# A change to a kernel

A Trainium2 kernel in raw Bass. Each change is traced through the code before it is run; then its result is given, and at the end why.

## The inputs

From the reference program:

~~~python
D_MODEL = 1024
BATCH = 1
SEQ = 512
DEPTH = 2
N_HEADS = 8
Q_LORA = 256
KV_LORA = 128
QK_NOPE = 64
QK_ROPE = 32
QK_DIM = QK_NOPE + QK_ROPE
V_DIM = 64
ATTN_WIDTH = N_HEADS * V_DIM
ROPE_THETA = 10000.0
Q_BLOCK = 128
D_SSM = 512
GROUP_CH = 16
N_GROUPS = D_SSM // GROUP_CH
STATE = 64
DT_MIN = 0.001
DT_MAX = 0.1
D_FF = ((8 * D_MODEL + 3 * 256 - 1) // (3 * 256)) * 256
IN_COLS = Q_LORA + KV_LORA + QK_ROPE + D_SSM + 2 * D_MODEL
EPS = 1e-6
kernel_name = "mla_s5_gated_hybrid_encoder"
_drawn_inputs = setup_inputs
def setup_inputs(seed: int = 0) -> dict:
    key = jax.random.key(seed)
    ks = jax.random.split(key, 32)
    def nrm(k, shape, fan_in):
        return jax.random.normal(k, shape, jnp.float32) * (fan_in ** -0.5)
    def gain(k, shape):
        return 1.0 + 0.02 * jax.random.normal(k, shape, jnp.float32)
    L = DEPTH
    n_idx = jnp.arange(STATE, dtype=jnp.float32)
    lam_re = -0.5 + 0.01 * jax.random.normal(ks[15], (L, 2, N_GROUPS, STATE), jnp.float32)
    lam_im = math.pi * n_idx + 0.01 * jax.random.normal(ks[16], (L, 2, N_GROUPS, STATE), jnp.float32)
    log_dt = jax.random.uniform(ks[17], (L, 2, N_GROUPS), jnp.float32,
                                minval=math.log(DT_MIN), maxval=math.log(DT_MAX))
    return {
        "x": jax.random.normal(ks[0], (BATCH, SEQ, D_MODEL), jnp.float32),
        "norm1_g": gain(ks[1], (L, D_MODEL)),
        "w_in": nrm(ks[2], (L, D_MODEL, IN_COLS), D_MODEL),
        "q_lat_g": gain(ks[3], (L, Q_LORA)),
        "w_uq": nrm(ks[4], (L, Q_LORA, N_HEADS * QK_DIM), Q_LORA),
        "kv_lat_g": gain(ks[5], (L, KV_LORA)),
        "w_uk": nrm(ks[6], (L, KV_LORA, N_HEADS * QK_NOPE), KV_LORA),
        "w_uv": nrm(ks[7], (L, KV_LORA, N_HEADS * V_DIM), KV_LORA),
        "q_norm_g": gain(ks[8], (L, QK_DIM)),
        "k_norm_g": gain(ks[9], (L, QK_DIM)),
        "w_attn_up": nrm(ks[10], (L, ATTN_WIDTH, D_MODEL), ATTN_WIDTH),
        "ssm_lam_re": lam_re,
        "ssm_lam_im": lam_im,
        "ssm_log_dt": log_dt,
        "ssm_b_re": nrm(ks[11], (L, 2, N_GROUPS, STATE, GROUP_CH), 2 * GROUP_CH),
        "ssm_b_im": nrm(ks[12], (L, 2, N_GROUPS, STATE, GROUP_CH), 2 * GROUP_CH),
        "ssm_c_re": nrm(ks[13], (L, 2, N_GROUPS, GROUP_CH, STATE), 2 * STATE),
        "ssm_c_im": nrm(ks[14], (L, 2, N_GROUPS, GROUP_CH, STATE), 2 * STATE),
        "ssm_d": jax.random.normal(ks[18], (L, D_SSM), jnp.float32),
        "w_glu": nrm(ks[19], (L, D_SSM, 2 * D_MODEL), D_SSM),
        "w_o": nrm(ks[20], (L, D_MODEL, D_MODEL), D_MODEL),
        "norm2_g": gain(ks[21], (L, D_MODEL)),
        "w_ffn_gate": nrm(ks[22], (L, D_MODEL, D_FF), D_MODEL),
        "w_ffn_up": nrm(ks[23], (L, D_MODEL, D_FF), D_MODEL),
        "w_ffn_down": nrm(ks[24], (L, D_FF, D_MODEL), D_FF),
    }
def setup_inputs(seed=0):
    import zlib
    import numpy as np
    out = dict(_drawn_inputs(seed))
    spreads = {}
    factors = {'norm1_g': 7.756,
     'q_lat_g': 8.0,
     'kv_lat_g': 8.0,
     'q_norm_g': 8.0,
     'k_norm_g': 8.0,
     'ssm_lam_re': 8.0,
     'ssm_b_re': 3.269,
     'ssm_b_im': 3.287,
     'ssm_c_re': 3.261,
     'ssm_c_im': 3.247,
     'norm2_g': 2.679}
    for name, (base, spread) in spreads.items():
        noise = np.random.default_rng([zlib.crc32(name.encode()), seed]).standard_normal(out[name].shape)
        drawn = base * np.exp(spread * noise) if base else spread * noise
        out[name] = jnp.asarray(drawn.astype(out[name].dtype))
    for name, factor in factors.items():
        out[name] = (out[name] * factor).astype(out[name].dtype)
    return out
~~~

## The kernel

This version passes the check below. Parts that the changes do not touch are left out, as marked.

~~~python
from contextlib import ExitStack
import numpy as np
import concourse.bass as bass
from concourse import mybir
ALU = mybir.AluOpType
ACT = mybir.ActivationFunctionType
AX = mybir.AxisListType
F32 = mybir.dt.float32
F32R = mybir.dt.float32r
P = 128
D_MODEL, SEQ, DEPTH = 1024, 512, 2
HEADS, QK, NOPE, ROPE, VD = 8, 96, 64, 32, 64
Q_LORA, KV_LORA = 256, 128
D_SSM, GCH, STATE = 512, 16, 64
D_FF = ((8 * D_MODEL + 3 * 256 - 1) // (3 * 256)) * 256
EPS = 1e-6
THETA = 10000.0
KT = D_MODEL // P
TT = SEQ // P
QC, LC = Q_LORA // P, (Q_LORA + KV_LORA) // P
LAT = Q_LORA + KV_LORA + ROPE
HALF = ROPE // 2
PAIRS = HEADS // 2
UNITS = 2 * TT
FB = D_FF // P
CHUNK = P // GCH
NCH = SEQ // CHUNK
BLOCKS = D_SSM // P
BG = P // GCH
PG = BG // 2
C8 = PG * 2
NPW = CHUNK + 1
KW = (2 * CHUNK - 1) * GCH
SPAD = NCH + 2
HC = D_MODEL // 2
S_U, S_LAT, S_GATE, S_ATT, S_UP, S_GLU, S_WO, S_FFN, S_DOWN = 0, 4, 8, 24, 28, 32, 40, 48, 92
SLABS = 116
RING = 4
STAGES = 2
AHEAD = 3
DOWN_SLABS = 12
C32 = BLOCKS * C8
PAR = 3 * C32 + 2 * C32 * GCH
DEEP = 3
QKV = 2 * (QK + NOPE + VD)
QKC = 2 * (QK + NOPE)
GCOLS = 2 * KT + LC
SM_SCALE = 1.0 / float(np.sqrt(QK))
MAGIC = 12582912.0
TWO_PI = 2 * np.pi
PI_A, PI_B = 6.28125, 0.00193500518798828125
PI_C = TWO_PI - PI_A - PI_B
PI_IN = 3.1415925
def build(nc, xT, stream, gcols, gqk, grows, dskip, params, cmat, rope, ident_in, out):
    with ExitStack() as ctx:
        def sem(name):
            return ctx.enter_context(nc.semaphore(name))
        def sb(name, shape, dt=F32):
            return ctx.enter_context(nc.sbuf_tensor(name, shape, dt))
        X = sb("X", [P, KT, SEQ])
# ... lines 61 to 69 left out
        ctab = sb("ctab", [P, 4, TT, HALF])
        dsk = sb("dsk", [GCH, DEPTH * BLOCKS * BG])
        csb = sb("csb", [P, 2, TT, HALF])
        SS = sb("SS", [P, SEQ])
        RS = sb("RS", [P, SEQ])
# ... lines 75 to 77 left out
        ast = sb("ast", [P, 2, TT * 2])
# ... lines 79 to 82 left out
        KD = sb("KD", [GCH, BG * GCH])
        KR = sb("KR", [P, TT, ROPE])
# ... lines 85 to 88 left out
        ARENA = 109 * 1024
        ctx.enter_context(nc.sbuf_tensor("arena", [P, ARENA // 4 + 8], F32))
        class Region:
            def __init__(self, at):
                self.at = at
            def take(self, name, shape, dt=F32):
                size = int(np.prod(shape[1:])) * 4
                size = (size + 31) // 32 * 32
                assert self.at + size <= ARENA, (name, self.at, size)
                t = nc.alloc_sbuf_tensor_at(name, shape, dt, offset=arena_at + self.at)
                self.at += size
                return t
        XGB = KT * SEQ * 4 * 2
# ... lines 102 to 114 left out
        LZ = r.take("LZ", [P, TT, LAT])
        U = r.take("U", [P, BG, NCH])
# ... lines 117 to 120 left out
        BB = r.take("BB", [P, 2, C32, GCH])
        BBb = r.take("BBb", [P, 2, C8, GCH])
        tmpp = r.take("tmpp", [P, 2, C8 // 2, P])
        BPI = r.take("BPI", [P, 2, C8, P])
# ... lines 125 to 128 left out
        CP = r.take("CP", [P, 2, C8, NPW * GCH])
        TR = r.take("TR", [P, 2, C8, NCH])
        decay = r.take("decay", [P, C8, NCH])
        S = r.take("S", [P, 2, C8, SPAD])
        Toep = r.take("Toep", [P, BG, P])
        Yb = r.take("Yb", [P, BG, NCH])
        r2 = Region(work_at)
        RV = r2.take("RV", [P, 2, C8 * NCH])
        RT = r2.take("RT", [P, 2, C8 * NCH])
        Kf = Region(work_at).take("Kf", [GCH, BG, KW])
        SC = Region(in_at).take("SC", [P, 2, C8 * NCH])
        r2 = Region(in_at)
# ... lines 141 to 144 left out
        r2 = Region(r.at - BG * NCH * 4 - BG * P * 4 - C8 * SPAD * 8 - C8 * NCH * 12)
# ... lines 146 to 149 left out
        rt = r.take("rt", [P, 4, TT, 2, HALF])
        latTh = r.take("latTh", [P, LC, SEQ], F32R)
        latTl = r.take("latTl", [P, LC, SEQ], F32R)
        QW = r.take("QW", [P, TT, 2, QK])
        KW_ = r.take("KW_", [P, TT, 2, QK])
        vh = r.take("vh", [P, TT, P], F32R)
        vl = r.take("vl", [P, TT, P], F32R)
# ... lines 157 to 161 left out
        oTh = r.take("oTh", [P, PAIRS, SEQ], F32R)
        r = Region(0)
        oTl = r.take("oTl", [P, PAIRS, SEQ], F32R)
        qkv = r.take("qkv", [P, TT, QKV])
# ... lines 166 to 178 left out
        u_scr = nc.dram_tensor("u_scr", [BLOCKS, P, CHUNK, NCH], F32).ap()
        y_scr = nc.dram_tensor("y_scr", [BLOCKS, P, CHUNK, NCH], F32).ap()
        ps = ctx.enter_context(nc.psum_tensor("ps", [P, 8, SEQ], F32))
# ... lines 182 to 218 left out
        k_ps = sem("k_ps")
        k_copied = sem("k_copied")
        k_ready = sem("k_ready")
        toep_loaded = sem("toep_loaded")
        v_ps = sem("v_ps")
        rot_done = sem("rot_done")
        s_ready = sem("s_ready")
        y_done = sem("y_done")
        y_copied = sem("y_copied")
        y_sent = sem("y_sent")
        y_loaded = sem("y_loaded")
        qkv_ps = sem("qkv_ps")
        qkv_copied = sem("qkv_copied")
        vh_ready = sem("vh_ready")
        v_ready = sem("v_ready")
        qk_sq = sem("qk_sq")
        qk_ss = sem("qk_ss")
        qk_rms = sem("qk_rms")
        qk_ready = sem("qk_ready")
        qkT_ps = sem("qkT_ps")
        qkTh_ready = sem("qkTh_ready")
        qkT_ready = sem("qkT_ready")
        score_ps = sem("score_ps")
        max_ready = sem("max_ready")
        exp_ready = sem("exp_ready")
        prob_ready = sem("prob_ready")
        pT_ps = sem("pT_ps")
        pTh_ready = sem("pTh_ready")
        pT_ready = sem("pT_ready")
        pv_done = sem("pv_done")
        oh_ready = sem("oh_ready")
        o_ready = sem("o_ready")
        up_free = sem("up_free")
        gelu_ready = sem("gelu_ready")
        gy_ready = sem("gy_ready")
        sig_ready = sem("sig_ready")
        mix_ready = sem("mix_ready")
# ... lines 256 to 263 left out
        hidl_ready = sem("hidl_ready")
        pool_entered = sem("pool_entered")
        entered = sem("entered")
        stored = sem("stored")
        TURN = ((0, 0), (2, 1), (1, 6), (3, 7))
        block = ctx.enter_context(nc.Block())
        @block.sync
        def _(sp):
            for k in range(KT):
                sp.dma_start(X[:, k, :], xT[k]).then_inc(x_loaded, 16)
                if k < STAGES:
                    sp.dma_start(stage[:, k, :], stream[k]).then_inc(staged[k], 16)
            with sp.Fori(1, DEPTH * SLABS // STAGES) as i:
                for s in range(STAGES):
                    sp.wait_ge(wl_ready, STAGES * i + (s + 1 - STAGES))
                    sp.dma_start(stage[:, s, :], stream[STAGES * i + s]).then_inc(staged[s], 16)
            sp.wait_ge(x_ready, KT * (DEPTH + 1))
            for k in range(KT):
                sp.dma_start(out[k], X[:, k, :]).then_inc(stored, 16)
            sp.wait_ge(stored, 16 * KT)
        @block.gpsimd
        def _(pool):
            pool.memset(ones[:], 1.0)
            pool.memset(eps[:], EPS)
            pool.drain().then_inc(const_set, 1)
            def remainder(n, s):
                pool.wait_ge(wh_ready, n + 1)
                pool.wait_ge(slab_done, n + 1)
                pool.tensor_tensor(wl[:, s, :], stage[:, s % STAGES, :], wh[:, s, :].bitcast(F32),
                                   ALU.subtract).then_inc(wl_ready, 1)
            with pool.Fori(0, DEPTH) as l:
                for n in range(S_GATE):
                    remainder(SLABS * l + n, n % RING)
                with pool.Fori(0, BLOCKS) as b:
                    for half in range(2):
                        if half == 0:
                            pool.wait_ge(pow_ready, l + 1)
                            pool.wait_ge(inT_ps, BLOCKS * l + b + 1)
                            pool.sem_inc(pool_entered, 1)
                        c0 = C8 // 2 * half
                        sh = [P, C8 // 2, CHUNK, GCH]
                        cols = bass.ds(C8 * b + c0, C8 // 2)
                        o = [BPI[:, r, c0:c0 + C8 // 2, :].rearrange("p c (s g) -> p c s g", g=GCH) for r in range(2)]
                        w = [pwi[:, r, cols, :][:, :, :, None].broadcast_to(sh) for r in range(2)]
                        a = [BB[:, r, cols, :][:, :, None, :].broadcast_to(sh) for r in range(2)]
                        t = [tmpp[:, r].rearrange("p c (s g) -> p c s g", g=GCH) for r in range(2)]
                        pool.tensor_tensor(o[0], a[0], w[0], ALU.mult)
                        pool.tensor_tensor(o[1], a[0], w[1], ALU.mult)
                        pool.tensor_tensor(t[0], a[1], w[1], ALU.mult)
                        pool.tensor_tensor(t[1], a[1], w[0], ALU.mult)
                        pool.drain()
                        pool.tensor_tensor(o[0], o[0], t[0], ALU.subtract)
                        pool.tensor_tensor(o[1], o[1], t[1], ALU.add).then_inc(bpi_ready, 1)
                        pool.drain()
                        for j in range(2):
                            remainder(SLABS * l + S_GATE + 4 * b + (2 * half + j), 2 * half + j)
                with pool.Fori(0, (SLABS - S_ATT) // RING) as i:
                    for s in range(RING):
                        remainder(SLABS * l + S_ATT + RING * i + s, s)
        @block.scalar
        def _(act):
            def copy(o, i, **kw):
                return act.activation(o, i, ACT.Copy, **kw)
            def split(l, n, j):
                act.wait_ge(staged[j % STAGES], 16 * (SLABS // STAGES * l + 1) + 8 * (n - j % STAGES))
                act.wait_ge(slab_done, SLABS * l + n + 1)
                copy(wh[:, j, :], stage[:, j % STAGES, :]).then_inc(wh_ready, 1)
            for src, dst in ((ident_in, ident[:]), (dskip, dsk[:]), (rope, csb[:].rearrange("p a t h -> p (a t h)"))):
                act.dma_start(dst, src).then_inc(const_loaded, 16)
            act.sem_inc(y_copied, 1)
            act.sem_inc(y_sent, 128)
            with act.Fori(0, DEPTH) as l:
                act.wait_ge(slab_done, RING + SLABS * l)
                act.dma_start(gcol[:], gcols[l]).then_inc(gain_loaded, 16)
                act.dma_start(gcol2[:], gqk[l]).then_inc(gain_loaded, 16)
                act.dma_start(grow[:].rearrange("p a q -> p (a q)"), grows[l]).then_inc(gain_loaded, 16)
                act.dma_start(par[:], params[l]).then_inc(par_loaded, 16)
# ... lines 341 to 364 left out
                for j in range(4):
                    if j:
                        split(l, S_U + AHEAD + j, (AHEAD + j) % RING)
                    act.wait_ge(u_taken, 4 * l + j + 1)
                    act.dma_start(u_scr[j], uT[:]).then_inc(u_sent, 16)
                for j in range(3):
                    split(l, S_LAT + AHEAD + j, (AHEAD + j) % RING)
                split(l, S_LAT + AHEAD + 3, (AHEAD + 3) % RING)
                act.wait_ge(slab_done, RING + SLABS * l + S_LAT + 4)
                act.wait_ge(rcol_ready, l + 1)
                for t in range(TT):
# ... lines 376 to 387 left out
                with act.Fori(0, BLOCKS) as b:
# ... lines 389 to 397 left out
                    for j in range(4):
                        split(l, S_GATE + AHEAD + 4 * b + j, (AHEAD + j) % RING)
                        if j == 2:
                            act.wait_ge(k_ps, BLOCKS * l + b + 1)
# ... lines 402 to 420 left out
                    for s in range(CHUNK):
                        act.dma_start(y_scr[b, :, s, :].rearrange("(g c) k -> c g k", c=GCH),
                                      Yb[s * GCH:(s + 1) * GCH, :, :]).then_inc(y_sent, 16)
                split(l, S_ATT + AHEAD, AHEAD)
                act.wait_ge(latT_ps, l + 1)
                for c in range(LC):
                    last = copy(latTh[:, c, :], ps[:, 5 + c, :], scale=gcol[:, 2 * KT + c:2 * KT + c + 1])
                last.then_inc(latTh_ready, 1)
                def raw(n, t):
                    act.wait_ge(qkv_ps, TT * n + t + 1)
                    copy(qkv[:, t, :], ps[:, 6 + t % 2, 0:QKV]).then_inc(qkv_copied, 1)
                def squares(n):
                    act.wait_ge(qkv_copied, TT * n + TT)
                    act.activation(qks[:], qkv[:, :, 0:QKC], ACT.Square).then_inc(qk_sq, 1)
                def root(n):
                    act.wait_ge(qk_ss, n + 1)
                    act.activation(ast[:], ast[:], ACT.Sqrt, bias=eps[:], scale=1.0 / QK).then_inc(qk_rms, 1)
                def turned(n):
                    for i, (c, bank) in enumerate(TURN):
                        act.wait_ge(qkT_ps, 4 * n + i + 1)
                        copy(qkTh[:, c, :], ps[0:QK, bank, :], scale=gcol2[:, c // 2:c // 2 + 1]).then_inc(qkTh_ready, 1)
                def units(hp, last):
                    n = PAIRS * l + hp
                    for u in range(UNITS + 2):
                        at = UNITS * n + u
                        if u < UNITS:
                            e, bank = u % DEEP, u % 2
                            act.wait_ge(max_ready, at + 1)
                            if u >= DEEP:
                                act.wait_ge(pT_ps, at - 2)
                            act.activation(prob[:, e, :], ps[:, bank, :], ACT.Exp, bias=nmx[:, e:e + 1],
                                           scale=SM_SCALE, accum_out=psm[:, e:e + 1]).then_inc(exp_ready, 1)
                        if u >= 2:
                            v = u - 2
                            act.wait_ge(pT_ps, at - 1)
                            if v >= 4 and v % 2 == 0:
                                act.wait_ge(pv_done, 4 * n + (v // 2 - 1))
                            copy(pTh[:, v // 2 % 2, :, v % 2 * P:(v % 2 + 1) * P],
                                 ps[:, 2 + v % 2, :].rearrange("p (t q) -> p t q", q=P)).then_inc(pTh_ready, 1)
                        if not last:
                            if 2 <= u < 2 + TT:
                                raw(n + 1, u - 2)
                            if u == 1 + TT:
                                squares(n + 1)
                            if u == 2 + TT:
                                root(n + 1)
                        elif u in (1, 3, 5):
                            split(l, S_UP + u // 2, u // 2)
                    if not last:
                        turned(n + 1)
                    act.wait_ge(pv_done, 4 * n + 4)
                    copy(oTh[0:VD, hp, :], ps[0:VD, 4, :])
                    copy(oTh[VD:P, hp, :], ps[VD:P, 5, :]).then_inc(oh_ready, 1)
                    if not last:
                        copy(vh[:], qkv[:, :, QKC:QKV]).then_inc(vh_ready, 1)
                for t in range(TT):
                    raw(PAIRS * l, t)
                squares(PAIRS * l)
                copy(vh[:], qkv[:, :, QKC:QKV]).then_inc(vh_ready, 1)
                root(PAIRS * l)
                turned(PAIRS * l)
                act.wait_ge(y_sent, 128 * (BLOCKS * l + BLOCKS + 1))
                with act.Fori(0, PAIRS - 1) as hp:
                    units(hp, False)
                units(PAIRS - 1, True)
                act.wait_ge(o_ready, PAIRS * l + PAIRS + 1)
                act.wait_ge(y_sent, 128 * (BLOCKS * l + BLOCKS + 1))
                act.dma_start(yT[:].rearrange("p b s k -> p b (s k)"),
                              y_scr.rearrange("b p s k -> p b (s k)")).then_inc(y_loaded, 16)
                for j in range(4):
                    split(l, S_UP + AHEAD + j, (AHEAD + j) % RING)
                    if j == 0:
                        act.wait_ge(y_loaded, 16 * l + 16)
                    if j >= 2:
                        act.wait_ge(gy_ready, BLOCKS * l + j - 1)
                    act.activation(gel[:, j % 2, :].rearrange("p (k s) -> p s k", s=CHUNK), yT[:, j, :, :],
                                   ACT.Gelu_apprx_tanh).then_inc(gelu_ready, 1)
                with act.Fori(0, KT // 4) as i:
                    for j in range(4):
                        m = 4 * i + j
                        split(l, S_GLU + AHEAD + m, (AHEAD + j) % RING)
                        act.wait_ge(slab_done, RING + SLABS * l + S_GLU + 1 + m)
                        act.wait_ge(mix_ready, KT * l + m + 1)
                        act.activation(sig[:, j % 2, :], ps[:, 5 + 2 * (j % 2), :], ACT.Sigmoid).then_inc(sig_ready, 1)
                with act.Fori(0, KT // 4) as i:
                    for j in range(4):
                        m = 4 * i + j
                        split(l, S_WO + AHEAD + m, (AHEAD + j) % RING)
                        act.wait_ge(xm_ready, KT * l + m + 5)
                        act.wait_ge(x2_ready, KT * l + m + 1)
# ... lines 511 to 513 left out
                act.activation(RS[:], ps[:, 0, :], ACT.Sqrt, bias=eps[:], scale=1.0 / D_MODEL).then_inc(rms_ready, 1)
                with act.Fori(0, FB // 2) as i:
                    for j in range(4):
                        split(l, S_FFN + AHEAD + 4 * i + j, (AHEAD + j) % RING)
                        if j % 2:
                            b = j // 2
# ... lines 520 to 522 left out
                            copy(hidh[:, 2 * i + b, :], hid[:, b, :]).then_inc(hidh_ready, 1)
                with act.Fori(0, 5) as i:
                    for j in range(4):
                        split(l, S_DOWN + AHEAD + 4 * i + j, (AHEAD + j) % RING)
                split(l, SLABS - 1, RING - 1)
        @block.vector
        def _(dve):
            tt, ts, stt, cp = dve.tensor_tensor, dve.tensor_scalar, dve.scalar_tensor_tensor, dve.tensor_copy
            MUL, ADD, SUB = ALU.mult, ALU.add, ALU.subtract
            def complex_product(o, a, b, t):
                tt(o[0], a[0], b[0], MUL)
                tt(o[1], a[0], b[1], MUL)
                tt(t[0], a[1], b[1], MUL)
                tt(t[1], a[1], b[0], MUL)
                dve.drain()
                tt(o[0], o[0], t[0], SUB)
                return tt(o[1], o[1], t[1], ADD)
# ... lines 540 to 543 left out
            with dve.Fori(0, DEPTH) as l:
                for k in range(KT):
# ... lines 546 to 549 left out
                    else:
                        tt(SS[:], SS[:], sq[:, k % 2, :], ADD).then_inc(xg_ready, 1)
                    dve.drain()
                f = lambda i, n=1: small[:, i, :] if n == 1 else small[:, i:i + n, :]
# ... lines 554 to 573 left out
                dve.drain()
                ts(f(5, 2), f(5, 2), TWO_PI / 4, None, ADD).then_inc(ang_ready, 1)
                dve.wait_ge(rms_ready, 2 * l + 1)
                dve.reciprocal(RS[:], RS[:]).then_inc(rs_ready, 1)
                dve.drain()
                for j in range(4):
                    dve.wait_ge(slab_done, RING + SLABS * l + S_U + j + 1)
                    if j:
                        dve.wait_ge(u_sent, 64 * l + 16 * j)
# ... lines 583 to 644 left out
                def gate(b, j):
                    dve.wait_ge(slab_done, RING + SLABS * l + S_GATE + 4 * b + (j + 1))
                    tt(gates[:, 4 * b + j, :], ps[:, j % 2, :], RS[:], MUL).then_inc(gate_free, 1)
                with dve.Fori(0, BLOCKS) as b:
# ... lines 649 to 668 left out
                    a = [Call[:, bass.ds(b, 1), r, :].rearrange("p o (c g) -> p (o c) g", g=GCH)[:, :, None, :]
                         .broadcast_to(sh) for r in range(2)]
                    t = [work[:, r, :].rearrange("p (c s g) -> p c s g", s=NPW, g=GCH) for r in range(2)]
                    tt(o[0], a[0], w[0], MUL)
# ... lines 673 to 677 left out
                    c0, c1 = (CP[:, r].rearrange("p c q -> p (c q)") for r in range(2))
                    tt(c0, c0, work[:, 0, :], SUB)
                    stt(c1, c1, -1.0, work[:, 1, :], MUL, SUB).then_inc(cp_ready, 1)
                    gate(b, 0)
                    dve.drain()
# ... lines 683 to 688 left out
                    dve.drain()
                    tt(RV[:, 0, :], RV[:, 0, :], RT[:, 0, :], ADD)
                    tt(RV[:, 1, :], RV[:, 1, :], RT[:, 1, :], SUB)
                    dve.drain()
                    dec = decay[:].rearrange("p c k -> p (c k)")
                    for r in range(2):
                        dve.tensor_tensor_scan(SC[:, r, :], dec, RV[:, r, :], 0.0, MUL, ADD)
                    dve.memset(S[:, :, :, 0], 0.0)
                    dve.drain()
# ... lines 698 to 706 left out
                    kd = KD[:].rearrange("p (g c) -> p g c", c=GCH)
                    tt(kd, ident[0:GCH, None, 0:GCH].broadcast_to([GCH, BG, GCH]),
                       dsk[:, bass.ds(BG * (BLOCKS * l + b), BG)][:, :, None].broadcast_to([GCH, BG, GCH]), MUL)
                    for gi in range(2):
                        kv = ps[0:GCH, 4 + 2 * gi:6 + 2 * gi, :].rearrange("p b (h c) -> p (b h) c", h=2)
                        tt(Kf[:, gi::2, mid:P], Kf[:, gi::2, mid:P], kv[:, :, 0:GCH], ADD)
                    dve.drain()
                    tt(Kf[:, :, mid:P], Kf[:, :, mid:P], kd, ADD).then_inc(k_ready, 1)
                    gate(b, 3)
                    dve.drain()
                dve.wait_ge(latTh_ready, l + 1)
                for c in range(LC):
                    last = stt(latTl[:, c, :], ps[:, 5 + c, :], gcol[:, 2 * KT + c:2 * KT + c + 1],
                               latTh[:, c, :].bitcast(F32), MUL, SUB)
                last.then_inc(latT_ready, 1)
                def sums(n):
                    dve.wait_ge(qk_sq, n + 1)
                    dve.tensor_reduce(ast[:, 0, :], qks[:, :, 0:2 * QK].rearrange("p t (h q) -> p t h q", h=2),
                                      AX.X, ADD)
                    dve.tensor_reduce(ast[:, 1, :], qks[:, :, 2 * QK:QKC].rearrange("p t (h q) -> p t h q", h=2),
                                      AX.X, ADD)
                    dve.drain()
                    k2 = ast[:, 1, :].rearrange("p (t h) -> p t h", h=2)
                    tt(k2, k2, kss[:, :, None].broadcast_to([P, TT, 2]), ADD).then_inc(qk_ss, 1)
                def normed(n):
                    dve.wait_ge(qk_rms, n + 1)
                    dve.reciprocal(ast[:], ast[:])
                    dve.drain()
                    r2 = [ast[:, c, :].rearrange("p (t h) -> p t h", h=2) for c in range(2)]
                    tt(QW[:], qkv[:, :, 0:2 * QK].rearrange("p t (h q) -> p t h q", h=2),
                       r2[0][:, :, :, None].broadcast_to([P, TT, 2, QK]), MUL)
                    tt(KW_[:, :, :, 0:NOPE], qkv[:, :, 2 * QK:QKC].rearrange("p t (h q) -> p t h q", h=2),
                       r2[1][:, :, :, None].broadcast_to([P, TT, 2, NOPE]), MUL)
                    tt(KW_[:, :, :, NOPE:QK], KR[:, :, None, :].broadcast_to([P, TT, 2, ROPE]),
                       r2[1][:, :, :, None].broadcast_to([P, TT, 2, ROPE]), MUL)
                    dve.drain()
                def rotated():
                    q1, q2 = QW[:, :, :, NOPE:NOPE + HALF], QW[:, :, :, NOPE + HALF:QK]
                    cs = [ctab[:, c, :, None, :].broadcast_to([P, TT, 2, HALF]) for c in range(4)]
                    for o, a, w in ((0, q1, cs[0]), (1, q2, cs[1]), (2, q2, cs[2]), (3, q1, cs[3])):
                        tt(rt[:, o], a, w, MUL)
                    dve.drain()
                    tt(q1, rt[:, 0], rt[:, 1], SUB)
                    tt(q2, rt[:, 2], rt[:, 3], ADD)
                    dve.drain().then_inc(qk_ready, 1)
                def turned(n):
                    for i, (c, bank) in enumerate(TURN):
                        dve.wait_ge(qkTh_ready, 4 * n + (i + 1))
                        stt(qkTl[:, c, :], ps[0:QK, bank, :], gcol2[:, c // 2:c // 2 + 1],
                            qkTh[:, c, :].bitcast(F32), MUL, SUB).then_inc(qkT_ready, 1)
                def v_rest(n):
                    dve.wait_ge(vh_ready, n + 1)
                    tt(vl[:], qkv[:, :, QKC:QKV], vh[:].bitcast(F32), SUB).then_inc(v_ready, 1)
                def units(hp, last):
                    n = PAIRS * l + hp
                    for u in range(UNITS + 2):
                        at = UNITS * n + u
                        if u < UNITS:
                            e = u % DEEP
                            dve.wait_ge(score_ps, at + 1)
                            dve.reduce_max(mxs[:, e:e + 1], ps[:, u % 2, :], AX.X)
                            dve.drain()
                            ts(nmx[:, e:e + 1], mxs[:, e:e + 1], -SM_SCALE, None, MUL).then_inc(max_ready, 1)
                        if 1 <= u <= UNITS:
                            e = (u - 1) % DEEP
                            dve.wait_ge(exp_ready, at)
                            dve.reciprocal(prc[:, e:e + 1], psm[:, e:e + 1])
                            dve.drain()
                            ts(prob[:, e, :], prob[:, e, :], prc[:, e:e + 1], None, MUL).then_inc(prob_ready, 1)
                        if u >= 2:
                            v = u - 2
                            o = (slice(None), v // 2 % 2, slice(None), slice(v % 2 * P, (v % 2 + 1) * P))
                            dve.wait_ge(pTh_ready, at - 1)
                            tt(pTl[o], ps[:, 2 + v % 2, :].rearrange("p (t q) -> p t q", q=P),
                               pTh[o].bitcast(F32), SUB).then_inc(pT_ready, 1)
                        if not last:
                            if u == 2 + TT:
                                sums(n + 1)
                            if u == 3 + TT:
                                normed(n + 1)
                                rotated()
                    if not last:
                        turned(n + 1)
                    dve.wait_ge(oh_ready, n + 1)
                    tt(oTl[0:VD, hp, :], ps[0:VD, 4, :], oTh[0:VD, hp, :].bitcast(F32), SUB)
                    tt(oTl[VD:P, hp, :], ps[VD:P, 5, :], oTh[VD:P, hp, :].bitcast(F32), SUB).then_inc(o_ready, 1)
                    if not last:
                        v_rest(n + 1)
                sums(PAIRS * l)
                v_rest(PAIRS * l)
                normed(PAIRS * l)
                rotated()
                turned(PAIRS * l)
                with dve.Fori(0, PAIRS - 1) as hp:
                    units(hp, False)
                units(PAIRS - 1, True)
                dve.wait_ge(gate_done, 2 * KT * l + 2 * KT)
                for j in range(4):
                    dve.wait_ge(slab_done, RING + SLABS * l + S_UP + j + 1)
                    for c in range(2):
                        m = 2 * j + c
                        tt(gates[:, m, :], gates[:, m, :], ps[:, 2 * (j % 2) + c, :], MUL).then_inc(up_free, 1)
                    dve.wait_ge(gelu_ready, BLOCKS * l + j + 1)
                    cp(gyh[:, j, :], gel[:, j % 2, :])
                    dve.drain()
                    tt(gyl[:, j, :], gel[:, j % 2, :], gyh[:, j, :].bitcast(F32), SUB).then_inc(gy_ready, 1)
                with dve.Fori(0, KT // 4) as i:
                    for j in range(4):
                        m = 4 * i + j
                        mx = mix[:, j % 2, :]
                        dve.drain()
                        dve.wait_ge(sig_ready, KT * l + m + 1)
                        tt(mx, ps[:, 4 + 2 * (j % 2), :], sig[:, j % 2, :], MUL)
                        dve.drain()
                        tt(mx, mx, gates[:, KT + m, :], MUL)
                        dve.drain()
                        tt(mx, mx, gates[:, m, :], ADD)
                        dve.drain()
                        cp(mixh[:, m, :], mx)
                        dve.drain()
                        tt(mixl[:, m, :], mx, mixh[:, m, :].bitcast(F32), SUB).then_inc(mix_ready, 1)
                dve.memset(SS[:], 0.0)
                with dve.Fori(0, KT // 4) as i:
                    for j in range(4):
                        m = 4 * i + j
                        dve.wait_ge(slab_done, RING + SLABS * l + S_WO + 1 + m)
                        tt(X[:, m, :], X[:, m, :], ps[:, j, :], ADD).then_inc(xm_ready, 1)
                        dve.drain()
                        dve.wait_ge(x2h_ready, KT * l + m + 1)
                        stt(xg2l[:, m, :], X[:, m, :], gcol[:, bass.ds(m + KT, 1)], xg2h[:, m, :].bitcast(F32), MUL, SUB)
                        tt(SS[:], SS[:], sq[:, j % 2, :], ADD).then_inc(x2_ready, 1)
                dve.wait_ge(rms_ready, 2 * l + 2)
                dve.reciprocal(RS[:], RS[:]).then_inc(rs_ready, 1)
                dve.drain()
                with dve.Fori(0, FB // 2) as i:
                    for b in range(2):
                        at = FB * l + 2 * i + (b + 1)
                        dve.wait_ge(slab_done, RING + SLABS * l + S_FFN + 4 * i + (2 * b + 1))
                        tt(act1[:, b, :], ps[:, 4 + 2 * b, :], RS[:], MUL).then_inc(gn_ready, 1)
                        dve.wait_ge(slab_done, RING + SLABS * l + S_FFN + 4 * i + (2 * b + 2))
                        tt(act2[:], ps[:, 5 + 2 * b, :], RS[:], MUL).then_inc(ffn_free, 1)
                        dve.drain()
# ... lines 849 to 851 left out
                        dve.wait_ge(hidh_ready, at)
                        tt(hidl[:, 2 * i + b, :], hid[:, b, :], hidh[:, 2 * i + b, :].bitcast(F32), SUB)\
                            .then_inc(hidl_ready, 1)
                for h in range(2):
                    dve.wait_ge(slab_done, RING + SLABS * l + S_DOWN + DOWN_SLABS * (h + 1))
                    for c in range(KT // 2):
                        m = KT // 2 * h + c
                        tt(X[:, m, :], X[:, m, :], ps[:, m, :], ADD).then_inc(x_ready, 1)
                dve.drain()
        @block.tensor
        def _(pe):
            def products(o, wt, x, start, stop):
                pe.matmul(o, wt[0], x[0], start=start, stop=False)
                pe.matmul(o, wt[0], x[1], start=False, stop=False)
                return pe.matmul(o, wt[1], x[0], start=False, stop=stop)
            def weight(s, a, n):
                return wh[:, s, a:a + n], wl[:, s, a:a + n]
            def enter():
                pe.sem_inc(entered, 1)
# ... lines 871 to 875 left out
            with pe.Fori(0, DEPTH) as l:
                def ready(n):
                    pe.wait_ge(wl_ready, SLABS * l + n + 1)
                for j in range(4):
                    ready(S_U + j)
# ... lines 881 to 886 left out
                    if j == 0:
                        pe.matmul(ps[:, 4, :], ones[:], SS[:], start=True, stop=True).then_inc(stat_ready, 1)
                    if j == 1:
                        pe.wait_ge(rs_ready, 2 * l + 1)
# ... lines 891 to 908 left out
                    def gate(j):
                        ready(S_GATE + 4 * b + j)
                        pe.wait_ge(gate_free, 2 * KT * l + 4 * b + (j + 1))
                        for k in range(KT):
                            last = products(ps[:, j % 2, :], weight(j, k * P, P), (xgh[:, k, :], xgl[:, k, :]),
                                            k == 0, k == KT - 1)
                        last.then_inc(slab_done, 1)
# ... lines 916 to 974 left out
                enter()
                def qkv_tile(hp, t):
                    n = PAIRS * l + hp
                    if t == 0:
                        pe.wait_ge(wl_ready, SLABS * l + S_ATT + hp + 1)
                    if t >= 2:
                        pe.wait_ge(qkv_copied, TT * n + t - 1)
# ... lines 982 to 990 left out
                def turn(n):
                    pe.wait_ge(qk_ready, n + 1)
                    pe.sem_inc(slab_done, 1)
                    for c, bank in TURN:
                        for t in range(TT):
                            last = pe.transpose(ps[0:QK, bank, t * P:(t + 1) * P], (QW, KW_)[c // 2][:, t, c % 2, :],
                                                ident[:])
                        last.then_inc(qkT_ps, 1)
                def units(hp, last_pair):
                    n = PAIRS * l + hp
                    for u in range(UNITS + 3):
                        at = UNITS * n + u
                        if u < UNITS:
                            h, tok = u // TT, slice((u % TT) * P, (u % TT + 1) * P)
                            if u % TT == 0:
                                pe.wait_ge(qkT_ready, 4 * n + 2 * (h + 1))
                            if u >= 2:
                                pe.wait_ge(exp_ready, at - 1)
                            products(ps[:, u % 2, :], (qkTh[:, h, tok], qkTl[:, h, tok]),
                                     (qkTh[:, 2 + h, :], qkTl[:, 2 + h, :]), True, True).then_inc(score_ps, 1)
                        if not last_pair and 1 <= u <= TT:
                            if u == 1:
                                pe.wait_ge(qkT_ready, 4 * n + 4)
                            qkv_tile(hp + 1, u - 1)
                        if 2 <= u < UNITS + 2:
                            v = u - 2
                            pe.wait_ge(prob_ready, at - 1)
                            if v >= 2:
                                pe.wait_ge(pT_ready, at - 3)
                            for t in range(TT):
                                last = pe.transpose(ps[:, 2 + v % 2, t * P:(t + 1) * P],
                                                    prob[:, v % DEEP, t * P:(t + 1) * P], ident[:])
                            last.then_inc(pT_ps, 1)
                        if u == UNITS + 1 and not last_pair:
                            pe.wait_ge(exp_ready, UNITS * n + UNITS)
                            turn(n + 1)
                        if u >= 4 and u % 2 == 0:
                            m = u // 2 - 2
                            h, tok = m // 2, slice(m % 2 * 2 * P, (m % 2 + 1) * 2 * P)
                            if m == 0:
                                pe.wait_ge(v_ready, n + 1)
                                pe.wait_ge(o_ready, n + 1)
                            pe.wait_ge(pT_ready, UNITS * n + 2 * m + 2)
                            for t in range(TT):
                                last = products(ps[:, 4 + h, tok], (vh[:, t, :], vl[:, t, :]),
                                                (pTh[:, m % 2, t, :], pTl[:, m % 2, t, :]), t == 0, t == TT - 1)
                            last.then_inc(pv_done, 1)
# ... lines 1038 to 1042 left out
                units(PAIRS - 1, True)
                pe.wait_ge(o_ready, PAIRS * l + PAIRS + 1)
                for j in range(4):
                    ready(S_UP + j)
# ... lines 1047 to 1073 left out
                pe.wait_ge(x2_ready, KT * l + KT + 2)
                pe.matmul(ps[:, 0, :], ones[:], SS[:], start=True, stop=True).then_inc(stat_ready, 1)
                with pe.Fori(0, FB // 2) as i:
                    for j in range(4):
# ... lines 1078 to 1098 left out
def lay_out(x, norm1_g, w_in, q_lat_g, w_uq, kv_lat_g, w_uk, w_uv, q_norm_g, k_norm_g,
            w_attn_up, ssm_lam_re, ssm_lam_im, ssm_log_dt, ssm_b_re, ssm_b_im, ssm_c_re,
            ssm_c_im, ssm_d, w_glu, w_o, norm2_g, w_ffn_gate, w_ffn_up, w_ffn_down):
    L = DEPTH
    def cols(w, n):
        _, k, m = w.shape
        return w.reshape(L, k // P, P, m // n, n).transpose(0, 3, 2, 1, 4)
    stream = np.zeros((L, SLABS, P, 1024), np.float32)
    def put(at, n, parts, col=0):
        parts = parts.reshape(L, n, P, -1)
        stream[:, at:at + n, :, col:col + parts.shape[-1]] = parts
# ... lines 1110 to 1126 left out
    def column(g):
        return g.reshape(L, -1, P).transpose(0, 2, 1)
# ... lines 1129 to 1133 left out
    def state(a):
        a = a.reshape((L, 2, BLOCKS, PG, 2, STATE, -1))
        return a.transpose(0, 4, 5, 2, 3, 1, 6).reshape(L, P, BLOCKS, -1)
# ... lines 1137 to 1148 left out
def kernel(**inputs):
# ... lines 1150 to 1154 left out
    for name, a in data.items():
        a = np.ascontiguousarray(a)
        arrays[f"in_{name}"] = a
        args.append(nc.dram_tensor(f"in_{name}", a.shape, mybir.dt.from_np(a.dtype), kind="ExternalInput").ap())
    args.append(nc.dram_tensor("out_x", (KT, P, SEQ), F32, kind="ExternalOutput").ap())
# ... lines 1160 to 1163 left out
~~~

## The check

Each version is built for the chip and then run in the instruction-level simulator with its race detector on. The run must end, and the outputs must be finite and agree with the reference within bounds. A version can fail by a data race, a semaphore race, a deadlock, NaN or inf, wrong values, a read of memory that it has not written, or a refusal by the build. The simulator fills memory that was never written with NaN and refuses most reads of bytes that still belong to an earlier tile.

## Change 1, to the kernel above

~~~diff
--- before.py
+++ after.py
@@ -234,6 +234,7 @@
         qk_sq = sem("qk_sq")
         qk_ss = sem("qk_ss")
         qk_rms = sem("qk_rms")
+        qk_inv = sem("qk_inv")
         qk_ready = sem("qk_ready")
         qkT_ps = sem("qkT_ps")
         qkTh_ready = sem("qkTh_ready")
@@ -317,9 +318,41 @@
                         pool.drain()
                         for j in range(2):
                             remainder(SLABS * l + S_GATE + 4 * b + (2 * half + j), 2 * half + j)
-                with pool.Fori(0, (SLABS - S_ATT) // RING) as i:
+                for j in range(PAIRS):
+                    remainder(SLABS * l + S_ATT + j, j)
+                def normed(n):
+                    pool.wait_ge(qk_inv, n + 1)
+                    pool.sem_inc(pool_entered, 1)
+                    r2 = [ast[:, c, :].rearrange("p (t h) -> p t h", h=2) for c in range(2)]
+                    pool.tensor_tensor(QW[:], qkv[:, :, 0:2 * QK].rearrange("p t (h q) -> p t h q", h=2),
+                       r2[0][:, :, :, None].broadcast_to([P, TT, 2, QK]), ALU.mult)
+                    pool.tensor_tensor(KW_[:, :, :, 0:NOPE], qkv[:, :, 2 * QK:QKC].rearrange("p t (h q) -> p t h q", h=2),
+                       r2[1][:, :, :, None].broadcast_to([P, TT, 2, NOPE]), ALU.mult)
+                    pool.tensor_tensor(KW_[:, :, :, NOPE:QK], KR[:, :, None, :].broadcast_to([P, TT, 2, ROPE]),
+                       r2[1][:, :, :, None].broadcast_to([P, TT, 2, ROPE]), ALU.mult)
+                    pool.drain()
+                def rotated():
+                    q1, q2 = QW[:, :, :, NOPE:NOPE + HALF], QW[:, :, :, NOPE + HALF:QK]
+                    cs = [ctab[:, c, :, None, :].broadcast_to([P, TT, 2, HALF]) for c in range(4)]
+                    for o, a, w in ((0, q1, cs[0]), (1, q2, cs[1]), (2, q2, cs[2]), (3, q1, cs[3])):
+                        pool.tensor_tensor(rt[:, o], a, w, ALU.mult)
+                    pool.drain()
+                    pool.tensor_tensor(q1, rt[:, 0], rt[:, 1], ALU.subtract)
+                    pool.tensor_tensor(q2, rt[:, 2], rt[:, 3], ALU.add)
+                    pool.drain().then_inc(qk_ready, 1)
+                def v_rest(n):
+                    pool.wait_ge(vh_ready, n + 1)
+                    pool.tensor_tensor(vl[:], qkv[:, :, QKC:QKV], vh[:].bitcast(F32), ALU.subtract).then_inc(v_ready, 1)
+                normed(PAIRS * l)
+                rotated()
+                v_rest(PAIRS * l)
+                with pool.Fori(0, PAIRS - 1) as hp:
+                    normed(PAIRS * l + hp + 1)
+                    rotated()
+                    v_rest(PAIRS * l + hp + 1)
+                with pool.Fori(0, (SLABS - S_UP) // RING) as i:
                     for s in range(RING):
-                        remainder(SLABS * l + S_ATT + RING * i + s, s)
+                        remainder(SLABS * l + S_UP + RING * i + s, s)
         @block.scalar
         def _(act):
             def copy(o, i, **kw):
@@ -450,6 +483,10 @@
                                 act.wait_ge(pT_ps, at - 2)
                             act.activation(prob[:, e, :], ps[:, bank, :], ACT.Exp, bias=nmx[:, e:e + 1],
                                            scale=SM_SCALE, accum_out=psm[:, e:e + 1]).then_inc(exp_ready, 1)
+                        if not last and 1 <= u <= TT:
+                            if u == 1:
+                                act.wait_ge(v_ready, n + 1)
+                            raw(n + 1, u - 1)
                         if u >= 2:
                             v = u - 2
                             act.wait_ge(pT_ps, at - 1)
@@ -458,11 +495,9 @@
                             copy(pTh[:, v // 2 % 2, :, v % 2 * P:(v % 2 + 1) * P],
                                  ps[:, 2 + v % 2, :].rearrange("p (t q) -> p t q", q=P)).then_inc(pTh_ready, 1)
                         if not last:
-                            if 2 <= u < 2 + TT:
-                                raw(n + 1, u - 2)
+                            if u == TT:
+                                squares(n + 1)
                             if u == 1 + TT:
-                                squares(n + 1)
-                            if u == 2 + TT:
                                 root(n + 1)
                         elif u in (1, 3, 5):
                             split(l, S_UP + u // 2, u // 2)
@@ -728,36 +763,19 @@
                     dve.drain()
                     k2 = ast[:, 1, :].rearrange("p (t h) -> p t h", h=2)
                     tt(k2, k2, kss[:, :, None].broadcast_to([P, TT, 2]), ADD).then_inc(qk_ss, 1)
-                def normed(n):
+                def inverse(n):
                     dve.wait_ge(qk_rms, n + 1)
-                    dve.reciprocal(ast[:], ast[:])
-                    dve.drain()
-                    r2 = [ast[:, c, :].rearrange("p (t h) -> p t h", h=2) for c in range(2)]
-                    tt(QW[:], qkv[:, :, 0:2 * QK].rearrange("p t (h q) -> p t h q", h=2),
-                       r2[0][:, :, :, None].broadcast_to([P, TT, 2, QK]), MUL)
-                    tt(KW_[:, :, :, 0:NOPE], qkv[:, :, 2 * QK:QKC].rearrange("p t (h q) -> p t h q", h=2),
-                       r2[1][:, :, :, None].broadcast_to([P, TT, 2, NOPE]), MUL)
-                    tt(KW_[:, :, :, NOPE:QK], KR[:, :, None, :].broadcast_to([P, TT, 2, ROPE]),
-                       r2[1][:, :, :, None].broadcast_to([P, TT, 2, ROPE]), MUL)
-                    dve.drain()
-                def rotated():
-                    q1, q2 = QW[:, :, :, NOPE:NOPE + HALF], QW[:, :, :, NOPE + HALF:QK]
-                    cs = [ctab[:, c, :, None, :].broadcast_to([P, TT, 2, HALF]) for c in range(4)]
-                    for o, a, w in ((0, q1, cs[0]), (1, q2, cs[1]), (2, q2, cs[2]), (3, q1, cs[3])):
-                        tt(rt[:, o], a, w, MUL)
-                    dve.drain()
-                    tt(q1, rt[:, 0], rt[:, 1], SUB)
-                    tt(q2, rt[:, 2], rt[:, 3], ADD)
-                    dve.drain().then_inc(qk_ready, 1)
+                    dve.reciprocal(ast[:], ast[:]).then_inc(qk_inv, 1)
                 def turned(n):
                     for i, (c, bank) in enumerate(TURN):
                         dve.wait_ge(qkTh_ready, 4 * n + (i + 1))
                         stt(qkTl[:, c, :], ps[0:QK, bank, :], gcol2[:, c // 2:c // 2 + 1],
                             qkTh[:, c, :].bitcast(F32), MUL, SUB).then_inc(qkT_ready, 1)
-                def v_rest(n):
-                    dve.wait_ge(vh_ready, n + 1)
-                    tt(vl[:], qkv[:, :, QKC:QKV], vh[:].bitcast(F32), SUB).then_inc(v_ready, 1)
-                def units(hp, last):
+                def output(hp):
+                    dve.wait_ge(oh_ready, PAIRS * l + hp + 1)
+                    tt(oTl[0:VD, hp, :], ps[0:VD, 4, :], oTh[0:VD, hp, :].bitcast(F32), SUB)
+                    tt(oTl[VD:P, hp, :], ps[VD:P, 5, :], oTh[VD:P, hp, :].bitcast(F32), SUB).then_inc(o_ready, 1)
+                def units(hp, first=False, last=False):
                     n = PAIRS * l + hp
                     for u in range(UNITS + 2):
                         at = UNITS * n + u
@@ -773,6 +791,8 @@
                             dve.reciprocal(prc[:, e:e + 1], psm[:, e:e + 1])
                             dve.drain()
                             ts(prob[:, e, :], prob[:, e, :], prc[:, e:e + 1], None, MUL).then_inc(prob_ready, 1)
+                        if u == 1 and not first:
+                            output(hp - 1)
                         if u >= 2:
                             v = u - 2
                             o = (slice(None), v // 2 % 2, slice(None), slice(v % 2 * P, (v % 2 + 1) * P))
@@ -780,26 +800,20 @@
                             tt(pTl[o], ps[:, 2 + v % 2, :].rearrange("p (t q) -> p t q", q=P),
                                pTh[o].bitcast(F32), SUB).then_inc(pT_ready, 1)
                         if not last:
+                            if u == 1 + TT:
+                                sums(n + 1)
                             if u == 2 + TT:
-                                sums(n + 1)
-                            if u == 3 + TT:
-                                normed(n + 1)
-                                rotated()
+                                inverse(n + 1)
                     if not last:
                         turned(n + 1)
-                    dve.wait_ge(oh_ready, n + 1)
-                    tt(oTl[0:VD, hp, :], ps[0:VD, 4, :], oTh[0:VD, hp, :].bitcast(F32), SUB)
-                    tt(oTl[VD:P, hp, :], ps[VD:P, 5, :], oTh[VD:P, hp, :].bitcast(F32), SUB).then_inc(o_ready, 1)
-                    if not last:
-                        v_rest(n + 1)
                 sums(PAIRS * l)
-                v_rest(PAIRS * l)
-                normed(PAIRS * l)
-                rotated()
+                inverse(PAIRS * l)
                 turned(PAIRS * l)
-                with dve.Fori(0, PAIRS - 1) as hp:
-                    units(hp, False)
-                units(PAIRS - 1, True)
+                units(0, first=True)
+                with dve.Fori(1, PAIRS - 1) as hp:
+                    units(hp)
+                units(PAIRS - 1, last=True)
+                output(PAIRS - 1)
                 dve.wait_ge(gate_done, 2 * KT * l + 2 * KT)
                 for j in range(4):
                     dve.wait_ge(slab_done, RING + SLABS * l + S_UP + j + 1)
~~~

### Trace

1. Hunks in order.
- H1: new semaphore `qk_inv`.
- H2 (pool): four `remainder` calls for `S_ATT + j` peeled out; `normed`, `rotated`, `v_rest` moved onto GpSimd (reads `ast`, `qkv`, `KR`, `ctab`, `vh`; writes `QW`, `KW_`, `rt`, `vl`); waits `qk_inv`, `vh_ready`; increments `qk_ready`, `v_ready` and, newly, `pool_entered`; tail loop starts at `S_UP`.
- H3 (act): `raw(n + 1, u - 1)` at u = 1..4, with `v_ready >= n + 1` at u = 1.
- H4 (act): `squares` at u = 4, `root` at u = 5.
- H5 (dve): `normed` becomes `inverse`; `rotated`, `v_rest` removed; `output(hp)` holds the `oTl` lines.
- H6 (dve): `output(hp - 1)` at u = 1.
- H7 (dve): `sums` at u = 5, `inverse` at u = 6; first pair peeled; `output(3)` after the last pair.

2. Legality. All new pool operands are `sb` or `Region.take` tensors in SBUF, none in `ps`. `vl` is F32R; `remainder` writes `wl`, a matmul operand formed the same way, from this engine. One more semaphore is a small addition.

3. Slab counts. (116 − 28)/4 = 22 trips plus 4 peeled calls = 92 = 116 − 24. Slots: 24 % 4 = 28 % 4 = 0, so j and s match.

4. Can the peeled remainders block `normed(4l)`? For l = 0, `remainder(27)` needs `wh_ready >= 28` and `slab_done >= 28`. `split(l, S_ATT + AHEAD, AHEAD)` precedes the prologue on act and itself waits `slab_done >= 28`. The `turn` increments give 29..32 (RING offset 4 plus 24 slabs = 28 before them), so 28 does not depend on `qk_ready`. Remainder 28 needs `split(l, S_UP)` at u = 1 of the last pair; pool has finished `v_rest(3)` by then, which needs only act's `vh` copy at the end of pair 2. No cycle.

5. Attention waits, n = 0. act u = 1: `v_ready >= 1` needs pool `v_rest(0)`, after `normed(0)`, needing `inverse(0)`, `root(0)`: all prologue. `raw(1, 0)` needs `qkv_ps >= 5`, from PE u = 1, behind score(1) and `qkT_ready >= 4` only. act u = 3: `raw(1, 2)` needs PE `qkv_tile(1, 2)`: `qkv_copied >= 5` (given at u = 1), behind score(3) (`exp_ready >= 2`) and the u = 2 transposes (`prob_ready >= 1`, dve u = 1). act u = 4: `raw(1, 3)` needs PE u = 4 score (`exp_ready >= 3`), and PE u = 3 transposes (`prob_ready >= 2`, dve u = 2). `root(1)` at act u = 5 needs `sums(1)` at dve u = 5, which follows `exp_ready >= 5` and `pTh_ready >= 4`, both given earlier on act. `inverse(1)` at dve u = 6 follows `pTh_ready >= 5`, from act u = 6, after root. Every wait is met.

6. n = 1 to 3. act u = 1 `v_ready >= 2`: `v_rest(1)` needs `vh_ready >= 2`, issued at the end of act's pair 0. dve `output(0)` at u = 1 needs `oh_ready >= 1`, also earlier. PE waits `o_ready >= n + 1` only at u = 4. `o_ready` still rises four times a layer, `qk_inv` reaches n + 1 at `inverse(n)`.

7. `qkv`. Does `raw(n + 1)` overwrite under pool's reads? `normed(n)` drains, `v_rest(n)` increments `v_ready` on completion, and act waits for n + 1. The `vh` copy of `qkv` precedes `vh_ready`, hence `v_ready`. Pool's reads of new `qkv` follow `qkv_copied` → `qk_sq` → `qk_ss` → `qk_rms` → `qk_inv`. Next layer: PE's m = 0 waits `v_ready >= 4` for the last `v_rest`.

8. `ast`, `qks`. `sums(n + 1)` overwrites `ast` after `qk_sq >= n + 2`, which act gives after the `v_ready` wait, so pool's drained reads are done. `squares(n + 1)` follows `root(n)`'s wait on `qk_ss`.

9. `QW`, `KW_`, `rt`. Pool's writes for n + 1 follow `qk_inv >= n + 2`; dve's `turned(n)` waited `qkTh_ready >= 4n + 4`, after `qkT_ps`, so PE's transposes of pair n are complete. Drains separate each write from its read inside pool, and all use the same partitions. `KR`, `ctab`, formerly read in dve order, are written in omitted lines; dve's drains precede `qk_inv`. `rt` overlays earlier SSM buffers; pool's first write follows `qk_inv`, after dve's SSM loop. The `y_sent` wait sits after `turned` on act in both versions; the overlay offsets are not printed.

10. `vl`, `vh`. `v_rest(n + 1)` writes `vl` after `vh_ready >= n + 2`, incremented after `act.wait_ge(pv_done, 4 * n + 4)`; PE's reads are finished. act's overwrite of `vh` follows `pv_done`, which follows `v_ready >= n + 1`.

11. Banks 4 and 5. `output(n − 1)` reads them at dve u = 1. PE's next write there is m = 0 behind `pe.wait_ge(o_ready, n + 1)`; with the initial offset of 1 (`o_ready >= PAIRS * l + PAIRS + 1` after four increments) this is `output(n − 1)`. act reads 4 and 5 only before `oh_ready`. `TURN` uses 0, 1, 6, 7. `raw` reads `6 + t % 2` while dve reads 0, 1 or 4, 5; dve's `turned(n)` reads of 6, 7 precede `qkT_ready >= 4n + 4`, which PE waits before `qkv_tile`. No shared bank.

12. Same-engine neighbours on dve. `sums(n + 1)` tensor_reduce writes `ast` after the removed drain; `turned(n)` and drained units lie between. `inverse` follows its `qk_rms` wait. On pool `v_rest` is followed by `normed` on disjoint outputs. `output(3)` writes `oTl` at `Region(0)`; its last write still precedes PE's `o_ready >= 4l + 5`.

13. `pool_entered`. It was incremented once per SSM block, after `pool.wait_ge(inT_ps, ...)`: 4 a layer. `normed` adds 4 more a layer, so the value stands at 8 instead of 4 entering layer 1. No printed line waits on it. Its partner `entered` is likewise only incremented in print, by `enter()`, directly after or before waits at phase entry. The change leaves every omitted line untouched, so a wait there scaled as `BLOCKS * l + b + 1` would pass early in layer 1; such a wait is not printed and the verdict cannot rest on it. The printed pattern, a wait followed by a bare `sem_inc`, is repeated in `normed` exactly as in the block loop.

14. Semaphore ambiguity. `qk_inv`, `qk_ready`, `v_ready` each keep a single producer, incremented once per n on an engine instruction or drain. Increments n + 1 cannot precede waits of n out of order: `qk_inv` n + 2 depends on act's `v_ready >= n + 1`. act's wait on `v_ready` adds a second waiter only.

15. Weighing. No cycle, count mismatch or unordered access appears in the printed lines. The riskiest new access is act's earlier `raw(n + 1, u - 1)` overwrite of `qkv` against pool's reads, closed by `act.wait_ge(v_ready, n + 1)`; next is the delayed `output` on banks 4 and 5, closed by `pe.wait_ge(o_ready, n + 1)`. Residual risk lies in `pool_entered`, the overlay of `rt`, and the builder's treatment of the pool operands. The version is expected to pass.

Verdict before the run: it passes the check (chance of passing: 66 in 100).

### Result

The version passed the check.

## Why change 1 passed

A near version failed with a data race:

~~~text
RaceCondition: Single-core race (core 0)
WRITE(qkv_99) without proper synchronization with prior op READ(qkv_99) which is Pool instruction #93, but this WRITE is only synchronized with Pool instructions through #92.
Prior Instruction I-359 :  PL TensorTensor wait:S[vh_ready]>=R[Pool_tmp_342] out=[dt.float32r@vl_91_set:[[512, 128], [1, 512]]] in=[dt.float32@qkv_99_set+320:[[1792, 128], [448, 4], [1, 128]], dt.float32@vh_90_set:[[512, 128], [1, 512]]] op=AluOpType.subtract  update:S[v_ready]++1
[cut]
~~~

From that version to this one:

~~~diff
--- before.py
+++ after.py
@@ -485,4 +485,6 @@
                                            scale=SM_SCALE, accum_out=psm[:, e:e + 1]).then_inc(exp_ready, 1)
                         if not last and 1 <= u <= TT:
+                            if u == 1:
+                                act.wait_ge(v_ready, n + 1)
                             raw(n + 1, u - 1)
                         if u >= 2:
~~~

The exposed access is the activation engine's overwrite of `qkv` by `raw(n + 1, u - 1)`. `v_rest(n)` now runs on GpSimd and reads `qkv[:, :, QKC:QKV]`. The copy for t = 0 writes columns 0 to 447 of that token tile, which include 320 to 447.

Before the change, `v_rest` ran on the vector engine ahead of the `dve.drain()` that precedes `max_ready`, which act awaits at u = 0. The move loses that order. Act's other link to pool, `qk_ready` → `turn` → `qkT_ps`, reaches only the drain in `rotated()`, and `v_rest` comes after it. PE's own `v_ready` wait stands at u = 4, too late. `act.wait_ge(v_ready, n + 1)` at u = 1 closes the gap, since `v_ready` rises on completion of the subtraction.

The near version lacks that line. Its message names I-359 as the read: wait on `vh_ready`, output `vl`, input `qkv` at offset 320 (`QKC`), step 448 (`QKV`) between token tiles. The write's own line is cut; `raw`'s copy is the only printed writer of `qkv`. The write was ordered only through Pool #92, likely by that drain.

The rule comes from the message and from the Trainium skill, "Trainium Architecture — The Big Picture": engines are ordered only by semaphores. The pass is a simulator result; a chip was not run.

The trace in hindsight. Step 7 decided it, naming `act.wait_ge(v_ready, n + 1)`.

Step 4 is false in "pool has finished `v_rest(3)` by then": act has no `v_ready` wait in the last pair, so nothing puts `v_rest(3)` ahead of `split(l, S_UP)` at u = 1. No cycle follows, since `v_rest(3)` does not wait on that split and remainder 28 comes after it in pool's order.

Step 5 is false in "behind score(1) and `qkT_ready >= 4` only": `qkv_tile(1, 0)` also waits `wl_ready >= 26` (24 + 1 + 1), met by the peeled `remainder(25, 1)`.

Step 11 is false in "dve reads 0, 1 or 4, 5": it also reads banks 2 and 3 for `pTl`. Banks 6 and 7 stay clear.

Steps 2 (`wl`), 4 (the offset 4), 9 (`KR`, `ctab`, `rt`), 11 (the `o_ready` offset) and 13 rested on left-out lines.

The pass settles, for the build and simulator, the doubts on `pool_entered` (8 a layer), the `rt` overlay and the float32r `vl` output on GpSimd.

To carry over. When a read moves to another engine in raw Bass, check that the next writer of that buffer is ordered behind the moved instruction's completion. A semaphore chain that leaves that engine at an earlier drain does not cover it.
